# Hybrid layer: chunked attention, causal convolution, squared-ReLU MLP, gated embedding, final normalisation

A Trainium2 kernel in Tile, and a series of changes to it. Each change is traced through the code, then its result is given.

The kernel runs one layer over 17 tiles of 128 tokens: tile 0 holds the sample batches and tiles 1 to 16 the prompt. Phase A normalises the input and feeds the gated convolution, phase B projects q, k and v and calls `chunk_attention` per chunk of 64 tokens, and later phases add the output projection, the MLP and the gated embedding. Most large matmuls split fp32 operands into a high and a low part and sum three products in PSUM; ScalarE, VectorE and GpSimd handle copies, softmax, norms and convolution taps. In phase B, `VA[c]` is a transposed value tile with chunk `c` in rows 0 to 63 and, when 128 columns are transposed, chunk `c + 1` in rows 64 to 127. Tiles come from pools with a fixed number of slots per tag, and semaphores derived from each tile's reads and writes order the engines.

## The inputs

The reference program's inputs, by name, type and shape:

~~~text
x_prompt: float32 [1, 2048, 1024]
x_sample: float32 [8, 16, 1024]
p_prompt: float32 [1, 1, 2048, 256]
p_sample: float32 [1, 8, 16, 256]
cache_k: float32 [1, 8, 128, 2, 64]
cache_v: float32 [1, 8, 128, 2, 64]
state_conv: float32 [1, 8, 30, 512]
norm_mix: float32 [1, 1024]
w_in: float32 [1, 1024, 1792]
sinks: float32 [1, 8]
conv_w: float32 [1, 31, 512]
conv_b: float32 [1, 512]
ln_g: float32 [1, 512]
ln_b: float32 [1, 512]
attn_out_g: float32 [1, 512]
conv_out_g: float32 [1, 512]
w_out: float32 [1, 1024, 1024]
norm_ffn: float32 [1, 1024]
w_up: float32 [1, 1024, 4096]
w_down: float32 [1, 4096, 1024]
norm_ple: float32 [1, 1024]
w_ple_gate: float32 [1, 1024, 1024]
w_ple: float32 [1, 256, 1024]
final_norm: float32 [1024]
~~~

## The kernel

This version passes the check below.

~~~python
from contextlib import ExitStack, contextmanager
import concourse.bass as bass
import concourse.tile as tile
from concourse import mybir
from concourse.bass_utils import run_bass_kernel_spmd
from concourse.masks import make_identity
F32 = mybir.dt.float32
F32R = mybir.dt.float32r
AF = mybir.ActivationFunctionType
ALU = mybir.AluOpType
AX = mybir.AxisListType
PSUM = bass.MemoryType.PSUM
DRAM = bass.MemoryType.DRAM
P = 128
D = 1024
KD = D // P
SEQ = 2048
NPT = SEQ // P
NT = NPT + 1
DB = 8
DS = 16
CC = 512
KC = 31
HALO = KC - 1
DFF = 4096
NFF = DFF // P
PLE = 256
EPS = 1e-6
ALN = 512
CH = 64
NCHUNK = SEQ // CH
CACHE = 128
SCALE = 0.125
A_BLOCKS = [[0, 1, 2], [3, 4, 5], [6, 7, 8], [9, 10, 11], [12, 13, 14], [15, 16]]
CONV_A = [([0], (3,)), ([1, 2, 3, 4], (2, 3)), ([5, 6, 7, 8], (3,))]
CONV_LATE = [([9, 10, 11, 12], (3,)), ([13, 14, 15, 16], (3,))]
A_STEPS = {1: 4, 2: 4, 3: 3, 4: 3}
B_STEPS = (2, 1)
LATE_C = 1
BEHIND = 300
B_BLOCKS = [[0, 1, 2]] + [[1 + 2 * i, 2 + 2 * i] for i in range(1, NPT // 2)]
F_BLOCKS = [[1, 2, 3, 4], [5, 6, 7, 8], [9, 10, 11, 12], [13, 14, 15], [16, 0]]
FB = 4
GRP = 4
NW, RAW, XNB = 8, 3, 4
UPB = 3
EARLY = 7
PRE, PREO = 3000, 600
NRM, NRM2 = "avaa", "vavp"
TAILC, TAILP = 26, 28
@contextmanager
def later(tc, by):
    tc.cur_priority += by
    yield
    tc.cur_priority -= by
def hymba_layer(tc, a):
    nc = tc.nc
    ctx = ExitStack()
    with ctx:
        build(ctx, tc, nc, a)
def build(ctx, tc, nc, a):
    def col(t):
        return t * P
    def y_rows(t):
        if t == 0:
            return a["y_sample"]
        return a["y_prompt"][(t - 1) * P:t * P, :]
    dram = ctx.enter_context(tc.tile_pool(name="dram", bufs=1, space=DRAM))
    H = dram.tile([P, KD, 2, NT * P], F32, name="H")
    M = [dram.tile([P, 8, P], F32, name=f"M{t}") for t in range(NT)]
    X1 = [dram.tile([P, D], F32, name=f"X1_{t}") for t in range(NT)]
    X2 = [dram.tile([P, D], F32, name=f"X2_{t}") for t in range(NT)]
    const = ctx.enter_context(tc.tile_pool(name="const", bufs=1))
    ident = const.tile([P, P], F32, name="ident")
    make_identity(nc, ident)
    mhalf = const.tile([P, 2], F32, name="mhalf")
    nc.vector.memset(mhalf, -0.5)
    ones = const.tile([P, 2], F32, name="ones")
    nc.vector.memset(ones, 1.0)
    def rstd(out, ss, inv, w=1):
        e = nc.gpsimd
        e.tensor_scalar(out, ss, inv, EPS, ALU.mult, ALU.add)
        e.tensor_tensor(out, out, mhalf[:, 0:w], ALU.pow)
    rs1 = const.tile([P, NT], F32, name="rs1")
    vec = const.tile([P, 173], F32, name="vec")
    g_mix, g_b = vec[:, 0:8], vec[:, 8:12]
    g_attn, g_conv, g_ffn, g_ple = vec[:, 20:24], vec[:, 24:28], vec[:, 28:36], vec[:, 36:44]
    sinkp, sinks = vec[:, 44:48], vec[:, 48:49]
    cw = vec[:, 49:173].rearrange("p (j c) -> p j c", c=4)
    lnr = const.tile([P, 2, CC], F32, name="lnr")
    ors = const.tile([P, NT, 2], F32, name="ors")
    nsink = const.tile([P, 5], F32, name="nsink")
    nsinkp, nsinks = nsink[:, 0:4], nsink[:, 4:5]
    def pool(stack, name, bufs=2, side="left", space=None):
        kw = dict(space=space) if space is not None else dict(side=side)
        return stack.enter_context(tc.tile_pool(name=name, bufs=bufs, reuse_waits="tile", **kw))
    def split(hi, lo, src, eng=None):
        nc.scalar.copy(hi, src)
        (eng or nc.gpsimd).tensor_tensor(lo, src, hi.bitcast(F32), ALU.subtract)
    wpool = pool(ctx, "wpool", NW)
    def weight(src, scale=None, lo_eng=None):
        raw = wpool.tile([P, D], F32, name="raw", bufs=RAW, align_bytes=ALN)
        nc.sync.dma_start(raw, src)
        w = wpool.tile([P, 2, D], F32R, name="w", align_bytes=ALN)
        if scale is None:
            split(w[:, 0], w[:, 1], raw, lo_eng)
        else:
            nc.scalar.activation(w[:, 0], raw, AF.Copy, scale=scale)
            nc.vector.scalar_tensor_tensor(w[:, 1], raw, scale, w[:, 0].bitcast(F32), ALU.mult, ALU.subtract)
        return w
    cpool = pool(ctx, "cpool")
    psc = pool(ctx, "psc", 1, space=PSUM)
    mix = ExitStack()
    upool = pool(mix, "upool", 1)
    U = [(upool if i < 2 else cpool).tile([P, 4, HALO + 512], F32, name=f"U{i}", bufs=1) for i in range(4)]
    US = upool.tile([P, 4, DB, HALO + DS], F32, name="US", bufs=1)
    nc.gpsimd.memset(U[0][:, :, 0:HALO], 0.0)
    def conv_post(accs, off, t):
        tp = psc.tile([P, CC], F32, name="c")
        for cb in range(4):
            nc.tensor.transpose(tp[:, cb * P:(cb + 1) * P], accs[cb][:, off:off + P], ident)
        st = cpool.tile([P, 6], F32, name="st")
        mv = cpool.tile([P, 2], F32, name="mv")
        nc.vector.bn_stats(st, tp)
        nc.vector.bn_aggr(mv, st)
        rs = cpool.tile([P, 1], F32, name="lrs")
        rstd(rs, mv[:, 1:2], 1.0)
        nc.vector.scalar_tensor_tensor(tp, tp, mv[:, 0:1], lnr[:, 0], ALU.subtract, ALU.mult)
        z = cpool.tile([P, CC], F32, name="z", bufs=1)
        nc.vector.scalar_tensor_tensor(z, tp, rs, lnr[:, 1], ALU.mult, ALU.add)
        nc.scalar.activation(tp, z, AF.Tanh)
        nc.vector.scalar_tensor_tensor(z, tp, 1.0, z, ALU.add, ALU.mult)
        ss = cpool.tile([P, 1], F32, name="lss")
        nc.scalar.activation(tp, z, AF.Square, accum_out=ss)
        rstd(ors[:, t, 1:2], ss, 1.0 / CC)
        zt = psc.tile([P, CC], F32, name="c")
        for cb in range(4):
            nc.tensor.transpose(zt[:, cb * P:(cb + 1) * P], z[:, cb * P:(cb + 1) * P], ident)
        zc = cpool.tile([P, 4, P], F32, name="zc", tag="z", bufs=1)
        nc.scalar.copy(zc.rearrange("p k n -> p (k n)"), zt)
        nc.sync.dma_start(M[t][:, 4:8, :], zc)
    def conv_steps(tiles, pcb):
        n = len(tiles) * P
        c0 = (tiles[0] - 1) * P
        def shape(x):
            return x[:, 0:n].rearrange("p (b s) -> p b s", b=DB) if tiles[0] == 0 else x[:, 0:n]
        tall = [cpool.tile([P, 512], F32, name="acc", bufs=4) for _ in range(4)]
        accs = [shape(x) for x in tall]
        def view(cb, j):
            if tiles[0] == 0:
                return US[:, cb, :, j:j + DS]
            return U[c0 // 512][:, cb, c0 % 512 + j:c0 % 512 + j + n]
        own = [(cb, j) for cb in range(4) if cb not in pcb for j in range(KC)]
        per = len(own) // KC
        for j in range(KC):
            for cb in pcb:
                w_, acc = cw[:, j, cb:cb + 1], accs[cb]
                if j == 0:
                    nc.gpsimd.tensor_scalar(acc, view(cb, j), w_, g_b[:, cb:cb + 1], ALU.mult, ALU.add)
                else:
                    t = shape(cpool.tile([P, 512], F32, name="tap", align_bytes=ALN))
                    nc.scalar.activation(t, view(cb, j), AF.Copy, scale=w_)
                    nc.gpsimd.tensor_tensor(acc, acc, t, ALU.add)
            for cb, i in own[j * per:(j + 1) * per]:
                w_ = cw[:, i, cb:cb + 1]
                if i == 0:
                    pacc = shape(psc.tile([P, CC], F32, name="c"))
                    nc.vector.tensor_scalar(pacc, view(cb, i), w_, g_b[:, cb:cb + 1], ALU.mult, ALU.add)
                else:
                    nc.vector.scalar_tensor_tensor(accs[cb] if i == KC - 1 else pacc, view(cb, i), w_, pacc,
                                                   ALU.mult, ALU.add)
            yield
        for i, t in enumerate(tiles):
            conv_post(tall, i * P, t)
            yield
    def steps(gen, k, *after):
        with ExitStack() as st:
            st.enter_context(later(tc, BEHIND))
            for i in after:
                st.enter_context(tc.issue_after(i.ins))
            for _ in range(k):
                next(gen, None)
    conv_a = (x for block in CONV_A for x in conv_steps(*block))
    conv_l = (x for block in CONV_LATE for x in conv_steps(*block))
    pa = ExitStack()
    apool = pool(pa, "apool", side="right")
    psa = pool(pa, "psa", space=PSUM)
    xt_q = {}
    def load_x(t):
        xt = apool.tile([P, D], F32, name="xt", bufs=3)
        nc.sync.dma_start(xt, a["x"][t])
        xt_q[t] = xt
    w_ag = [None] * 8
    def load_w_in(i, lo_eng=None):
        return weight(a["w_in"][i].rearrange("p k n -> p (k n)"), 0.5 if 6 <= i < 10 else None, lo_eng)
    def norm_tile(t, first):
        xt = xt_q.pop(t)
        xn = apool.tile([P, D], F32, name="xn", bufs=3)
        ss = apool.tile([P, 1], F32, name="ss", bufs=4)
        nc.scalar.activation(xn, xt, AF.Square, accum_out=ss)
        rs = apool.tile([P, 1], F32, name="rs", bufs=4)
        rstd(rs, ss, 1.0 / D)
        if first:
            nc.vector.tensor_scalar(xn, xt, rs, None, ALU.mult)
        else:
            nc.scalar.activation(xn, xt, AF.Copy, scale=rs)
        return xn
    def transpose_split(dst, xns, gain, ps, tag, bufs):
        n = len(xns) * P
        for k in range(KD):
            tp = ps.tile([P, 512], F32, name=tag, bufs=bufs)
            for i, xn in enumerate(xns):
                nc.tensor.transpose(tp[:, i * P:(i + 1) * P], xn[:, k * P:(k + 1) * P], ident)
            d = dst(k)
            nc.scalar.activation(d[:, 0, 0:n], tp[:, 0:n], AF.Copy, scale=gain[:, k:k + 1])
            nc.vector.scalar_tensor_tensor(d[:, 1, 0:n], tp[:, 0:n], gain[:, k:k + 1],
                                           d[:, 0, 0:n].bitcast(F32), ALU.mult, ALU.subtract)
    def proj(ps, w, act, n):
        i = 0
        for k in range(KD):
            m = act(k)
            for wp, ap_ in ((0, 0), (0, 1), (1, 0)):
                nc.tensor.matmul(ps, w(wp, k), m[:, ap_, 0:n], start=(i == 0), stop=(i == 3 * KD - 1))
                i += 1
    for t in A_BLOCKS[0]:
        load_x(t)
    nc.sync.dma_start(vec, a["vec"])
    xns0 = [norm_tile(t, True) for t in A_BLOCKS[0]]
    w_ag[0] = load_w_in(6)
    w_ag[4] = load_w_in(10, nc.vector)
    nc.sync.dma_start(lnr, a["lnr"].partition_broadcast(P))
    nc.gpsimd.tensor_scalar(lnr, lnr, 0.5, None, ALU.mult)
    nc.vector.tensor_scalar(nsink, vec[:, 44:49], -1.0, None, ALU.mult)
    for bi, tiles in enumerate(A_BLOCKS):
        n = len(tiles) * P
        for t in tiles if bi else ():
            load_x(t)
        xns = [norm_tile(t, False) for t in tiles] if bi else xns0
        hns = [apool.tile([P, 2, 2, 384], F32R, name="hn", bufs=7, align_bytes=ALN) for _ in range(KD // 2)]
        transpose_split(lambda k: hns[k // 2][:, k % 2], xns, g_mix, psa, "tr", 3)
        for k in range(0, KD, 2):
            nc.sync.dma_start(H[:, k:k + 2, :, col(tiles[0]):col(tiles[0]) + n],
                              hns[k // 2][:, :, :, 0:n].bitcast(F32))
        if bi == 0:
            for i in (1, 5, 2, 6, 3, 7):
                w_ag[i] = load_w_in(6 + i)
            usr = apool.tile([P, D], F32, name="xt", bufs=3)[:, 0:960].rearrange("p (c b r) -> p c b r", c=4, b=DB)
            nc.sync.dma_start(usr, a["state_t"])
            for cb in range(4):
                nc.scalar.copy(US[:, cb, :, 0:HALO], usr[:, cb])
        for cb in range(4):
            pa_ = psa.tile([P, 512], F32, name="mm", bufs=4)
            proj(pa_[:, 0:n], lambda wp, k: w_ag[cb][:, wp, k * P:(k + 1) * P], lambda k: hns[k // 2][:, k % 2], n)
            pg_ = psa.tile([P, 512], F32, name="mm", bufs=4)
            proj(pg_[:, 0:n], lambda wp, k: w_ag[4 + cb][:, wp, k * P:(k + 1) * P], lambda k: hns[k // 2][:, k % 2], n)
            th = apool.tile([P, 384], F32, name="tg", bufs=2)
            ta = nc.scalar.activation(th[:, 0:n], pg_[:, 0:n], AF.Tanh, scale=0.5)
            o = 0
            if tiles[0] == 0:
                glu = nc.vector.scalar_tensor_tensor(
                    US[:, cb, :, HALO:HALO + DS], th[:, 0:P].rearrange("p (b s) -> p b s", b=DB), 1.0,
                    pa_[:, 0:P].rearrange("p (b s) -> p b s", b=DB), ALU.add, ALU.mult)
                o = P
            while o < n:
                c0 = col(tiles[0]) + o - P
                w = min(n - o, 512 - c0 % 512)
                ub, c0 = U[c0 // 512], HALO + c0 % 512
                glu = nc.vector.scalar_tensor_tensor(ub[:, cb, c0:c0 + w], th[:, o:o + w], 1.0, pa_[:, o:o + w],
                                               ALU.add, ALU.mult)
                o += w
            steps(conv_a, A_STEPS.get(bi, 0), glu, ta)
        for t in tiles:
            if t in (4, 8, 12):
                nc.gpsimd.tensor_copy(U[t // 4][:, :, 0:HALO], U[t // 4 - 1][:, :, 512:512 + HALO])
    pa.close()
    pb = ExitStack()
    psmp = ExitStack()
    spool = pool(psmp, "spool", 1, side="right")
    kn = spool.tile([P, DB, DS], F32, name="kn")
    qb = spool.tile([P, DB, 2, 4, DS], F32, name="qb")
    vtn = spool.tile([P, P], F32, name="vtn")
    bpool = pool(pb, "bpool", side="right")
    psb = pool(pb, "psb", space=PSUM)
    def load_h(tiles):
        hns = []
        for k in range(KD):
            h = bpool.tile([P, 2, 384], F32R, name="hnb", bufs=8, align_bytes=ALN)
            n = len(tiles) * P
            ld = nc.sync.dma_start(h[:, :, 0:n].bitcast(F32), H[:, k, :, col(tiles[0]):col(tiles[0]) + n])
            hns.append(h)
        return hns, ld
    wq = {}
    with later(tc, -PRE):
        hns0 = load_h(B_BLOCKS[0])
        for i in (4, 5, 0, 1, 2, 3):
            wq[i] = load_w_in(i, nc.vector if i in (4, 0, 2) else None)
    VA = {}
    def softmax(pl, sps, nk, npair, negs, sk):
        mx = pl.tile([P, 4], F32, name="mx")
        g = npair // len(sps)
        for i, s in enumerate(sps):
            nc.vector.tensor_reduce(mx[:, i * g:(i + 1) * g], s, AX.X, ALU.max)
        nm = pl.tile([P, 4], F32, name="nm")
        nc.vector.scalar_tensor_tensor(nm[:, 0:npair], mx[:, 0:npair], -SCALE, negs, ALU.mult, ALU.min)
        pr_ = pl.tile([P, 4, 192], F32, name="pr")
        den = pl.tile([P, 4], F32, name="den")
        for i in range(npair):
            nc.scalar.activation(pr_[:, i, 0:nk], sps[i // g][:, i % g, :], AF.Exp,
                                 bias=nm[:, i:i + 1], scale=SCALE, accum_out=den[:, i:i + 1])
        es = pl.tile([P, 4], F32, name="es")
        nc.vector.tensor_tensor(es[:, 0:npair], nm[:, 0:npair], sk, ALU.add)
        ex = nc.scalar.activation(es[:, 0:npair], es[:, 0:npair], AF.Exp)
        nc.vector.tensor_tensor(den[:, 0:npair], den[:, 0:npair], es[:, 0:npair], ALU.add)
        rc = pl.tile([P, 4], F32, name="rc")
        return pr_, rc, (nc.vector.reciprocal(rc[:, 0:npair], den[:, 0:npair]), ex)
    def chunk_attention(c, qt, qi, kt, mta, moff):
        npv = min(c, 2) * CH
        nk = npv + CH
        k0 = P + qi * CH - npv
        sps = []
        for kv in range(2):
            s = psb.tile([P, 512], F32, name="s")
            sv = s[:, 0:384].rearrange("p (g n) -> p g n", g=2)
            for p in range(2):
                nc.tensor.matmul(sv[:, p, 0:nk],
                                 qt[kv * 64:(kv + 1) * 64, qi, 2 * p:2 * p + 2].rearrange("p j q -> p (j q)"),
                                 kt[kv * 64:(kv + 1) * 64, k0:k0 + nk], start=True, stop=True)
            sps.append(sv[:, :, 0:nk])
        pr_, rc, last = softmax(bpool, sps, nk, 4, nsinkp, sinkp)
        for i in range(4):
            pv, ri = pr_[:, i, 0:nk], rc[:, i:i + 1]
            e_ = (NRM2 if c >= TAILC else NRM)[i]
            if e_ == 'a':
                nc.scalar.activation(pv, pv, AF.Copy, scale=ri)
            else:
                (nc.gpsimd if e_ == 'p' else nc.vector).tensor_scalar(pv, pv, ri, None, ALU.mult)
        pts = []
        if npv:
            t1 = psb.tile([P, 512], F32, name="pt")
            for i in range(4):
                nc.tensor.transpose(t1[0:npv, i * P:(i + 1) * P], pr_[:, i, 0:npv], ident)
            p1 = bpool.tile([P, 4, P], F32, name="p1")
            nc.scalar.copy(p1[0:npv], t1[0:npv, :].rearrange("p (i r) -> p i r", i=4))
            pts.append((p1, VA[c - npv // CH], npv))
        t2 = psb.tile([P, 512], F32, name="pt")
        for i in range(4):
            nc.tensor.transpose(t2[0:CH, i * P:(i + 1) * P], pr_[:, i, npv:nk], ident)
        p2 = bpool.tile([P, 4, P], F32, name="p2")
        (nc.vector.tensor_copy if c >= TAILP else nc.scalar.copy)(p2[0:CH], t2[0:CH, :].rearrange("p (i r) -> p i r", i=4))
        pts.append((p2, VA[c], CH))
        o = psb.tile([P, 512], F32, name="o", bufs=1)
        for j, (pp, va, n) in enumerate(pts):
            for kv in range(2):
                nc.tensor.matmul(o[kv * 64:(kv + 1) * 64, kv * 256:(kv + 1) * 256], va[0:n, kv * 64:(kv + 1) * 64],
                                 pp[0:n, 2 * kv:2 * kv + 2].rearrange("k i r -> k (i r)"),
                                 start=(j == 0), stop=(j == len(pts) - 1))
        for kv in range(2):
            hv = slice(kv * 64, (kv + 1) * 64)
            nc.scalar.copy(mta[hv, :, moff:moff + CH],
                           o[hv, kv * 256:(kv + 1) * 256].rearrange("p (j q) -> p j q", j=4))
        return last
    mts = spool.tile([P, 4, P], F32, name="mts")
    def sample_batch(b):
        vc = bpool.tile([P, P], F32, name="vc")
        nc.sync.dma_start(vc, a["cache_vt"][:, b])
        ks = bpool.tile([P, CACHE + DS], F32, name="ks")
        nc.sync.dma_start(ks[:, 0:CACHE], a["cache_kt"][:, b])
        nc.scalar.copy(ks[:, CACHE:CACHE + DS], kn[:, b])
        tp = psb.tile([P, 512], F32, name="pt")
        nc.tensor.transpose(tp[0:DS, 0:P], vtn[:, b * DS:(b + 1) * DS], ident)
        vn = bpool.tile([P, P], F32, name="vn")
        nc.scalar.copy(vn[0:DS], tp[0:DS, 0:P])
        s = psb.tile([P, 512], F32, name="s")
        nc.tensor.matmul(s[:, 0:CACHE + DS], qb[:, b].rearrange("p v j s -> p (v j s)"), ks, start=True, stop=True)
        pr_, rc, _ = softmax(bpool, [s[:, 0:CACHE + DS].rearrange("p (g n) -> p g n", g=1)], CACHE + DS, 1,
                          nsinks, sinks)
        tp = psb.tile([P, 512], F32, name="pt")
        nc.tensor.transpose(tp[:, 0:P], pr_[:, 0, 0:CACHE], ident)
        nc.tensor.transpose(tp[0:DS, P:2 * P], pr_[:, 0, CACHE:CACHE + DS], ident)
        p1 = bpool.tile([P, 4, P], F32, name="p1")
        nc.scalar.copy(p1[:, 0, :], tp[:, 0:P])
        nc.scalar.copy(p1[0:DS, 1, :], tp[0:DS, P:2 * P])
        o = psb.tile([P, 512], F32, name="o", bufs=1)
        nc.tensor.matmul(o[:, 0:P], p1[:, 0, :], vc, start=True, stop=False)
        nc.tensor.matmul(o[:, 0:P], p1[0:DS, 1, :], vn[0:DS], start=False, stop=True)
        on = bpool.tile([P, P], F32, name="on")
        nc.vector.tensor_scalar(on, o[:, 0:P], rc[:, 0:1], None, ALU.mult)
        ot = psb.tile([P, 512], F32, name="pt")
        nc.tensor.transpose(ot[:, 0:P], on, ident)
        for kv in range(2):
            nc.scalar.copy(
                mts[kv * 64:(kv + 1) * 64, :, b * DS:(b + 1) * DS],
                ot[kv * 64:(kv + 1) * 64, kv * 64:(kv + 1) * 64].rearrange("p (j s) -> p j s", j=4))
    def attn_stat(t, mta):
        sq = psb.tile([P, 512], F32, name="pt").rearrange("p (j n) -> p j n", j=4)
        nc.scalar.activation(sq, mta, AF.Square)
        sr = bpool.tile([P, P], F32, name="sra", bufs=1)
        nc.vector.tensor_reduce(sr, sq.rearrange("p j n -> p n j"), AX.X, ALU.add)
        st = psb.tile([P, 512], F32, name="pt")
        nc.tensor.matmul(st[:, 0:1], sr, ones[:, 0:1], start=True, stop=True)
        nc.vector.tensor_scalar(ors[:, t, 0:1], st[:, 0:1], 1.0 / CC, EPS, ALU.mult, ALU.add)
        nc.gpsimd.tensor_tensor(ors[:, t, 0:1], ors[:, t, 0:1], mhalf[:, 0:1], ALU.pow)
    nc.gpsimd.memset(qb, 0.0)
    for bi, tiles in enumerate(B_BLOCKS):
        n = len(tiles) * P
        hns, ld = load_h(tiles) if bi else hns0
        o = P if tiles[0] == 0 else 0
        pos = col(tiles[0]) + o - P
        qt = bpool.tile([P, 4, 4, CH], F32, name="qt")
        kt_n = bpool.tile([P, P + 256], F32, name="kt")
        vt_n = bpool.tile([P, CH + 256], F32, name="vt")
        if pos:
            nc.scalar.copy(kt_n[:, 0:P], kt[:, 256:256 + P])
            nc.scalar.copy(vt_n[:, 0:CH], vt[:, 256:256 + CH])
        kt, vt = kt_n, vt_n
        for i in (4, 5, 0, 1, 2, 3):
            ps = psb.tile([P, 512], F32, name="mm")
            proj(ps[:, 0:n], lambda wp, k: wq[i][:, wp, k * P:(k + 1) * P], lambda k: hns[k], n)
            src = ps[:, o:n]
            if i < 4:
                dst = qt[:, :, i, :]
                src = src.rearrange("p (c q) -> p c q", q=CH)
            elif i == 4:
                dst = kt[:, P:P + 256]
            else:
                dst = vt[:, CH:CH + 256]
            nc.scalar.copy(dst, src)
            if o:
                src = ps[:, 0:P].rearrange("p (b s) -> p b s", b=DB)
                if i == 4:
                    nc.vector.tensor_copy(kn, src)
                elif i == 5:
                    nc.vector.tensor_copy(vtn, ps[:, 0:P])
                else:
                    for kv in range(2):
                        hf_ = slice(kv * 64, (kv + 1) * 64)
                        nc.vector.tensor_copy(qb[hf_, :, kv, i, :], src[hf_])
        if o:
            nc.sync.dma_start(a["new_k_sample"].rearrange("p (b s) -> p b s", b=DB), kn)
            nc.sync.dma_start(a["new_v_sample"], vtn)
        n -= o
        c0 = pos // CH
        nch = n // CH
        for c in range(max(c0 - 1, 0), c0 + nch):
            w = P if c < c0 + nch - 1 else CH
            tp = psb.tile([P, 512], F32, name="pt")
            nc.tensor.transpose(tp[0:w, 0:P], vt[:, CH + (c - c0) * CH:CH + (c - c0) * CH + w], ident)
            va = bpool.tile([P, P], F32, name="va", bufs=5)
            nc.scalar.copy(va[0:w, :], tp[0:w, 0:P])
            VA[c] = va
        if bi == len(B_BLOCKS) - 1:
            nc.sync.dma_start(a["new_v_prompt"], vt[:, CH + P:CH + 256])
            nc.sync.dma_start(a["new_k_prompt"], kt[:, 256:256 + P])
        if bi == 3:
            nc.sync.dma_start(a["new_conv_sample"], US[:, :, :, DS:DS + HALO])
            nc.sync.dma_start(a["new_conv_prompt"], U[3][:, :, 512:512 + HALO])
        for i in range(nch):
            if i % 2 == 0:
                mta = bpool.tile([P, 4, P], F32, name="mta")
            late = chunk_attention(c0 + i, qt, i, kt, mta, i % 2 * CH)
            steps(conv_a, B_STEPS[i % 2], *late)
            if i == 1:
                sample_batch(bi)
            if i % 2:
                nc.sync.dma_start(M[1 + (c0 + i) // 2][:, 0:4, :], mta)
                attn_stat(1 + (c0 + i) // 2, mta)
    nc.sync.dma_start(M[0][:, 0:4, :], mts)
    attn_stat(0, mts)
    wo = [None] * KD
    def load_wo():
        for k in range(KD):
            g = g_attn[:, k:k + 1] if k < 4 else g_conv[:, k - 4:k - 3]
            wo[k] = weight(a["w_out"][k * P:(k + 1) * P, :], g)
    with later(tc, -PREO), tc.issue_after(ld.ins):
        load_wo()
    def residual(t, nh, xt, acc, h, ss):
        xs = xt[:, nh * 512:(nh + 1) * 512]
        nc.vector.scalar_tensor_tensor(xs, acc, ors[:, t, h:h + 1], xs, ALU.mult, ALU.add)
        if h:
            nc.scalar.activation(acc, xs, AF.Square, accum_out=ss[:, nh:nh + 1])
    def c_end(t, xt, ss):
        nc.sync.dma_start(X1[t], xt)
        nc.gpsimd.tensor_tensor(ss[:, 0:1], ss[:, 0:1], ss[:, 1:2], ALU.add)
        rstd(rs1[:, t:t + 1], ss[:, 0:1], 1.0 / D)
    def c_tile(t, ps_, mt, xt, ms, acct):
        nc.sync.dma_start(mt, M[t])
        nc.sync.dma_start(xt, a["x"][t])
        for i, m in enumerate(ms):
            split(m[:, 0], m[:, 1], mt[:, 2 * i:2 * i + 2])
        ss = cpool.tile([P, 2], F32, name="oss")
        for nh in range(2):
            for h in range(2):
                ps = ps_.tile([P, 512], F32, name="acc", **acct)
                i = 0
                for k in range(4 * h, 4 * h + 4):
                    for ap_, wp in ((0, 0), (0, 1), (1, 0)):
                        nc.tensor.matmul(ps, ms[k // 2][:, ap_, k % 2, :], wo[k][:, wp, nh * 512:(nh + 1) * 512],
                                         start=(i == 0), stop=(i == 11))
                        i += 1
                residual(t, nh, xt, ps, h, ss)
        c_end(t, xt, ss)
    C_EARLY = F_BLOCKS[0] + F_BLOCKS[1] + [0]
    for i, t in enumerate(C_EARLY[:EARLY]):
        if i % 2 == 0:
            xe = upool.tile([P, 2, D], F32, name="xe", tag=f"U{i // 2 % 2}", bufs=1)
        c_tile(t, psb, upool.tile([P, 8, P], F32, name="mte", tag="US", bufs=1), xe[:, i % 2],
               [bpool.tile([P, 2, 2, P], F32R, name="mse", tag="hnb", bufs=8, align_bytes=ALN) for _ in range(4)],
               dict(tag="mm"))
    pb.close()
    mix.close()
    pfl = ExitStack()
    hpool = pool(pfl, "hpool", 1)
    pc = ExitStack()
    opool = pool(pc, "opool", side="right")
    ps2 = pool(pc, "ps2", space=PSUM)
    hfs = {}
    def mlp_front(bi, ps, tag, bufs):
        tiles = F_BLOCKS[bi]
        hf = hpool.tile([P, KD, 2, FB * P], F32R, name="hf", align_bytes=ALN)
        hfs[bi] = hf
        xns = []
        for t in tiles:
            xn = hpool.tile([P, D], F32, name="xnf", bufs=XNB)
            nc.sync.dma_start(xn, X1[t])
            nc.vector.tensor_scalar(xn, xn, rs1[:, t:t + 1], None, ALU.mult)
            xns.append(xn)
        transpose_split(lambda k: hf[:, k, :, 0:len(tiles) * P], xns, g_ffn, ps, tag, bufs)
    for t in C_EARLY[EARLY:]:
        c_tile(t, ps2, opool.tile([P, 8, P], F32, name="mt"), opool.tile([P, D], F32, name="xc"),
               [opool.tile([P, 2, 2, P], F32R, name="ms", bufs=8, align_bytes=ALN) for _ in range(4)], dict(bufs=4))
        if t == F_BLOCKS[1][-1]:
            mlp_front(0, ps2, "sp", 2)
    pc.close()
    psmp.close()
    pf = ExitStack()
    fpool = pool(pf, "fpool", side="right")
    psf = pool(pf, "psf", 4, space=PSUM)
    def up_ps(name):
        return psf.tile([P, 512], F32, name=name, tag="up", bufs=UPB)
    def c_late_front(t):
        mt = hpool.tile([P, 8, P], F32, name="mtl", tag="xnf", bufs=XNB)
        xt = hpool.tile([P, D], F32, name="xcl", tag="xnf", bufs=XNB)
        nc.sync.dma_start(mt, M[t])
        nc.sync.dma_start(xt, a["x"][t])
        ms = []
        for h in range(2):
            m = fpool.tile([P, 2, 4, P], F32R, name="msl", tag="ht", bufs=GRP + 2, align_bytes=ALN)
            split(m[:, 0], m[:, 1], mt[:, 4 * h:4 * h + 4])
            ms.append(m)
        return xt, ms
    def c_late_half(t, h, xt, ms, ss):
        pd = [psf.tile([P, 512], F32, name="accl", tag="d") for _ in range(2)]
        i = 0
        for k in range(4):
            for ap_, wp in ((0, 0), (0, 1), (1, 0)):
                for nh in range(2):
                    nc.tensor.matmul(pd[nh], ms[h][:, ap_, k, :], wo[4 * h + k][:, wp, nh * 512:(nh + 1) * 512],
                                     start=(i == 0), stop=(i == 11))
                i += 1
        for nh in range(2):
            residual(t, nh, xt, pd[nh], h, ss)
    def c_late(tiles):
        load_wo()
        for i in range(0, len(tiles), 2):
            pair = [(t, *c_late_front(t), fpool.tile([P, 2], F32, name="osl", bufs=3)) for t in tiles[i:i + 2]]
            for h in range(2):
                for t, xt, ms, ss in pair:
                    c_late_half(t, h, xt, ms, ss)
            for t, xt, ms, ss in pair:
                c_end(t, xt, ss)
    def ple_front(t):
        x2 = fpool.tile([P, D], F32, name="x2", tag="accf", bufs=FB)
        nc.sync.dma_start(x2, X2[t])
        pe = cpool.tile([P, PLE], F32, name="pe", tag="acc", bufs=4)
        nc.sync.dma_start(pe, a["pt"][t])
        xn = hpool.tile([P, D], F32, name="xng", tag="xnf", bufs=XNB)
        ss = fpool.tile([P, 1], F32, name="fss", bufs=3)
        nc.scalar.activation(xn, x2, AF.Square, accum_out=ss)
        rs = fpool.tile([P, 1], F32, name="frs", bufs=3)
        rstd(rs, ss, 1.0 / D)
        nc.vector.tensor_scalar(xn, x2, rs, None, ALU.mult)
        xg = [fpool.tile([P, D], F32R, name="xg", tag="ht", bufs=GRP + 2, align_bytes=ALN) for _ in range(2)]
        xp = cpool.tile([P, 2, PLE], F32R, name="xp", tag="tap", align_bytes=ALN)
        split(xp[:, 0], xp[:, 1], pe)
        for q, nk in ((0, 4), (4, 4)):
            tp = up_ps("tr")
            for i in range(nk):
                nc.tensor.transpose(tp[:, i * P:(i + 1) * P], xn[:, (q + i) * P:(q + i + 1) * P], ident)
            sl = slice(q * P, (q + nk) * P)
            nc.scalar.copy(xg[0][:, sl], tp[:, 0:nk * P])
            nc.vector.tensor_tensor(xg[1][:, sl], tp[:, 0:nk * P], xg[0][:, sl].bitcast(F32), ALU.subtract)
        return x2, xg, xp
    order = [t for b in F_BLOCKS for t in b]
    wg, fr = [], {}
    fn = cpool.tile([P, D], F32, name="fn", tag="U2", bufs=1)
    nc.sync.dma_start(fn, a["final_norm"].partition_broadcast(P))
    def ple_start():
        wgh = hpool.tile([P, FB, 2, D], F32R, name="wgh", tag="hf", align_bytes=ALN)
        with later(tc, -PRE):
            for k in range(KD + 2):
                src = a["w_ple_gate"][k * P:(k + 1) * P, :] if k < KD else a["w_ple"][(k - KD) * P:(k - KD + 1) * P, :]
                g = g_ple[:, k:k + 1] if k < KD else 0.5
                if k < 5 or k == KD + 1:
                    w = weight(src, g)
                else:
                    w = wgh[:, k - 5]
                    raw = wpool.tile([P, D], F32, name="raw", bufs=RAW, align_bytes=ALN)
                    nc.sync.dma_start(raw, src)
                    nc.scalar.activation(w[:, 0], raw, AF.Copy, scale=g)
                    nc.vector.scalar_tensor_tensor(w[:, 1], raw, g, w[:, 0].bitcast(F32), ALU.mult, ALU.subtract)
                wg.append(w)
        fr[0] = ple_front(order[0])
    for bi, tiles in enumerate(F_BLOCKS):
        n = len(tiles) * P
        hf = hfs.pop(bi)
        accs = []
        for t in tiles:
            acc = fpool.tile([P, D], F32, name="accf", bufs=FB)
            nc.sync.dma_start(acc, X1[t])
            accs.append(acc)
        for g in range(NFF // GRP):
            last = g == NFF // GRP - 1
            if last and bi == LATE_C:
                c_late([t for b in F_BLOCKS[bi + 1:] for t in b if t])
            hts, wds = [], []
            for f in range(g * GRP, (g + 1) * GRP):
                wu = weight(a["w_up"][f].rearrange("p k n -> p (k n)"))
                wd = weight(a["w_down"][f * P:(f + 1) * P, :], None, nc.vector if f % 4 >= len(tiles) else None)
                wds.append(wd)
                ht = fpool.tile([P, 2, FB * P], F32R, name="ht", bufs=GRP + 2, align_bytes=ALN)
                hts.append(ht)
                ps = up_ps("up")
                proj(ps[:, 0:n], lambda wp, k: wu[:, wp, k * P:(k + 1) * P], lambda k: hf[:, k], n)
                r = fpool.tile([P, 512], F32, name="relu", bufs=2)
                nc.scalar.activation(r[:, 0:n], ps[:, 0:n], AF.Relu)
                sq = nc.scalar.activation(ht[:, 0, 0:n], r[:, 0:n], AF.Square)
                nc.vector.scalar_tensor_tensor(ps[:, 0:n], ps[:, 0:n], 0.0, r[:, 0:n], ALU.max, ALU.mult)
                hs = nc.vector.tensor_tensor(ht[:, 1, 0:n], ps[:, 0:n], ht[:, 0, 0:n].bitcast(F32), ALU.subtract)
                if f % 2:
                    steps(conv_l, 1, hs, sq)
            if last:
                if bi + 1 < len(F_BLOCKS):
                    mlp_front(bi + 1, psf, "up", UPB)
                else:
                    ple_start()
            for i, t in enumerate(tiles):
                pd = [psf.tile([P, 512], F32, name="d") for _ in range(2)]
                j = 0
                for f in range(GRP):
                    for hp, wp in ((0, 0), (0, 1), (1, 0)):
                        for nh in range(2):
                            nc.tensor.matmul(pd[nh], hts[f][:, hp, i * P:(i + 1) * P],
                                             wds[f][:, wp, nh * 512:(nh + 1) * 512],
                                             start=(j == 0), stop=(j == 3 * GRP - 1))
                        j += 1
                for nh in range(2):
                    xs = accs[i][:, nh * 512:(nh + 1) * 512]
                    ad = nc.vector.tensor_tensor(xs, pd[nh], xs, ALU.add)
                steps(conv_l, 1, ad, sq)
        for i, t in enumerate(tiles):
            nc.sync.dma_start(X2[t], accs[i])
    def ple_back(t, x2, xg, xp):
        ss = fpool.tile([P, 2], F32, name="gss", bufs=2)
        rs = fpool.tile([P, 2], F32, name="grs", bufs=2)
        yt = hpool.tile([P, D], F32, name="yt", tag="xnf", bufs=XNB)
        h0, h1 = slice(0, 512), slice(512, 1024)
        for nh, ns in enumerate((h0, h1)):
            pg = psf.tile([P, 512], F32, name="pg", tag="d")
            i = 0
            for k in range(KD):
                for ap_, wp in ((0, 0), (0, 1), (1, 0)):
                    nc.tensor.matmul(pg, xg[ap_][:, k * P:(k + 1) * P], wg[k][:, wp, ns],
                                     start=(i == 0), stop=(i == 3 * KD - 1))
                    i += 1
            pq = psf.tile([P, 512], F32, name="pq", tag="d")
            i = 0
            for k in range(2):
                for ap_, wp in ((0, 0), (0, 1), (1, 0)):
                    nc.tensor.matmul(pq, xp[:, ap_, k * P:(k + 1) * P], wg[KD + k][:, wp, ns],
                                     start=(i == 0), stop=(i == 5))
                    i += 1
            th = fpool.tile([P, 512], F32, name="thg", tag="relu", bufs=2)
            nc.scalar.activation(th, pg, AF.Tanh, scale=0.5)
            nc.vector.scalar_tensor_tensor(th, th, 1.0, pq, ALU.add, ALU.mult)
            nc.vector.tensor_tensor(x2[:, ns], x2[:, ns], th, ALU.add)
            nc.scalar.activation(th, x2[:, ns], AF.Square, accum_out=ss[:, nh:nh + 1])
            if nh == 0:
                nc.gpsimd.tensor_scalar(rs[:, 0:1], ss[:, 0:1], 1.0 / D, EPS, ALU.mult, ALU.add)
                nc.gpsimd.tensor_tensor(yt[:, h0], x2[:, h0], fn[:, h0], ALU.mult)
        nc.gpsimd.tensor_scalar(rs[:, 1:2], ss[:, 1:2], 1.0 / D, rs[:, 0:1], ALU.mult, ALU.add)
        nc.gpsimd.tensor_tensor(rs[:, 1:2], rs[:, 1:2], mhalf[:, 0:1], ALU.pow)
        nc.vector.scalar_tensor_tensor(yt[:, h1], x2[:, h1], rs[:, 1:2], fn[:, h1], ALU.mult, ALU.mult)
        nc.scalar.activation(yt[:, h0], yt[:, h0], AF.Copy, scale=rs[:, 1:2])
        for ns in (h0, h1):
            nc.sync.dma_start(y_rows(t)[:, ns], yt[:, ns])
    for i, t in enumerate(order):
        if i + 1 < NT:
            fr[i + 1] = ple_front(order[i + 1])
        ple_back(t, *fr.pop(i))
    pf.close()
    pfl.close()
_OUTS = [
    ("y_prompt", (SEQ, D)),
    ("y_sample", (DB * DS, D)),
    ("new_k_prompt", (P, CACHE)),
    ("new_v_prompt", (P, CACHE)),
    ("new_conv_prompt", (P, 4, HALO)),
    ("new_k_sample", (P, DB * DS)),
    ("new_v_sample", (P, DB * DS)),
    ("new_conv_sample", (P, 4, DB, HALO)),
]
def layout_in(inputs):
    import numpy as np
    g = {k: np.asarray(v) for k, v in inputs.items()}
    c = np.ascontiguousarray
    def cols(v):
        return v.reshape(-1, P).T
    def heads(v):
        return v.reshape(2, 4, 64, -1).transpose(1, 0, 2, 3).reshape(512, -1)
    w_in, w_out, sinks = g["w_in"][0], g["w_out"][0], g["sinks"][0]
    vec = np.concatenate([
        cols(g["norm_mix"][0]), cols(g["conv_b"][0]), cols(g["ln_g"][0]), cols(g["ln_b"][0]),
        heads(g["attn_out_g"][0]).reshape(4, P).T, cols(g["conv_out_g"][0]),
        cols(g["norm_ffn"][0]), cols(g["norm_ple"][0]),
        np.repeat(sinks.reshape(4, 2).T, 64, axis=0), np.repeat(sinks, 16)[:, None],
        g["conv_w"][0].reshape(KC * 4, P).T,
    ], axis=1)
    return {
        "x": c(np.concatenate([g["x_sample"].reshape(1, P, D), g["x_prompt"].reshape(NPT, P, D)])),
        "pt": c(np.concatenate([g["p_sample"].reshape(1, P, 2, P), g["p_prompt"].reshape(NPT, P, 2, P)])
                .transpose(0, 3, 2, 1)).reshape(NT, P, PLE),
        "vec": c(vec),
        "w_in": c(np.concatenate([heads(w_in[:, 0:512].T).T, w_in[:, 512:]], axis=1)
                  .reshape(KD, P, 14, P).transpose(2, 1, 0, 3)),
        "state_t": c(g["state_conv"][0].reshape(DB, HALO, 4, P).transpose(3, 2, 0, 1)),
        "cache_kt": c(g["cache_k"][0].reshape(DB, CACHE, P).transpose(2, 0, 1)),
        "cache_vt": c(g["cache_v"][0].reshape(DB, CACHE, P).transpose(1, 0, 2)),
        "w_out": c(np.concatenate([heads(w_out[0:512]), w_out[512:]])),
        "w_up": c(g["w_up"][0].reshape(KD, P, NFF, P).transpose(2, 1, 0, 3)),
        "w_down": c(g["w_down"][0]),
        "lnr": c(np.stack([g["ln_g"][0].reshape(-1), g["ln_b"][0].reshape(-1)])),
        "w_ple_gate": c(g["w_ple_gate"][0]),
        "w_ple": c(g["w_ple"][0]),
        "final_norm": c(g["final_norm"]),
    }
def layout_out(o):
    return (
        o["y_prompt"].reshape(1, SEQ, D),
        o["y_sample"].reshape(DB, DS, D),
        o["new_k_prompt"].T.reshape(1, 1, CACHE, 2, 64),
        o["new_v_prompt"].T.reshape(1, 1, CACHE, 2, 64),
        o["new_conv_prompt"].transpose(2, 1, 0).reshape(1, 1, HALO, CC),
        o["new_k_sample"].T.reshape(1, DB, DS, 2, 64),
        o["new_v_sample"].T.reshape(1, DB, DS, 2, 64),
        o["new_conv_sample"].transpose(2, 3, 1, 0).reshape(1, DB, HALO, CC),
    )
def kernel(**inputs):
    import numpy as np
    import concourse.bacc as bacc
    nc = bacc.Bacc("TRN2", target_bir_lowering=False, num_devices=1)
    arrays, aps = {}, {}
    for name, arr in layout_in(inputs).items():
        arrays["in_" + name] = arr
        aps[name] = nc.dram_tensor("in_" + name, arr.shape, mybir.dt.from_np(arr.dtype), kind="ExternalInput").ap()
    for name, shape in _OUTS:
        aps[name] = nc.dram_tensor("out_" + name, shape, F32, kind="ExternalOutput").ap()
    with tile.TileContext(nc, schedule_with_timeline_sim=True) as tc:
        hymba_layer(tc, aps)
    r = run_bass_kernel_spmd(nc, [arrays], core_ids=[0])
    got = layout_out({name: np.asarray(r.results[0]["out_" + name]) for name, _ in _OUTS})
    return tuple(np.ascontiguousarray(v) for v in got)
~~~

## The check

Each version is built for the chip and then run in the instruction-level simulator with its race detector on. The run must end, and the outputs must be finite and agree with the reference within bounds. A version can fail by a data race (a PSUM bank conflict among them), a semaphore race, a deadlock, NaN or inf, wrong values, a read of memory that it has not written, or a refusal by the build. The simulator fills memory that was never written with NaN and refuses most reads of bytes that still belong to an earlier tile. Tile gives a tile its slot at its first write; tiles of one tag take their slots in the order in which the code first writes them, while other ready work may be reordered; a deadlock over slots is found when the kernel is built.

## Change 1, to the kernel above

~~~diff
--- before.py
+++ after.py
@@ -295,7 +295,7 @@
         for i in (4, 5, 0, 1, 2, 3):
             wq[i] = load_w_in(i, nc.vector if i in (4, 0, 2) else None)
     VA = {}
-    def softmax(pl, sps, nk, npair, negs, sk):
+    def softmax(pl, sps, nk, npair, negs, sk, off=0):
         mx = pl.tile([P, 4], F32, name="mx")
         g = npair // len(sps)
         for i, s in enumerate(sps):
@@ -305,7 +305,7 @@
         pr_ = pl.tile([P, 4, 192], F32, name="pr")
         den = pl.tile([P, 4], F32, name="den")
         for i in range(npair):
-            nc.scalar.activation(pr_[:, i, 0:nk], sps[i // g][:, i % g, :], AF.Exp,
+            nc.scalar.activation(pr_[:, i, off:off + nk], sps[i // g][:, i % g, :], AF.Exp,
                                  bias=nm[:, i:i + 1], scale=SCALE, accum_out=den[:, i:i + 1])
         es = pl.tile([P, 4], F32, name="es")
         nc.vector.tensor_tensor(es[:, 0:npair], nm[:, 0:npair], sk, ALU.add)
@@ -326,38 +326,45 @@
                                  qt[kv * 64:(kv + 1) * 64, qi, 2 * p:2 * p + 2].rearrange("p j q -> p (j q)"),
                                  kt[kv * 64:(kv + 1) * 64, k0:k0 + nk], start=True, stop=True)
             sps.append(sv[:, :, 0:nk])
-        pr_, rc, last = softmax(bpool, sps, nk, 4, nsinkp, sinkp)
+        pr_, rc, last = softmax(bpool, sps, nk, 4, nsinkp, sinkp, P - npv if npv else 0)
+        if 0 < npv < P:
+            nc.gpsimd.memset(pr_[:, :, 0:P - npv], 0.0)
+        npv = P if npv else 0
+        nk = npv + CH
+        own = bpool.tile([P, 4, CH], F32, name="own")
         for i in range(4):
-            pv, ri = pr_[:, i, 0:nk], rc[:, i:i + 1]
-            e_ = (NRM2 if c >= TAILC else NRM)[i]
-            if e_ == 'a':
-                nc.scalar.activation(pv, pv, AF.Copy, scale=ri)
-            else:
-                (nc.gpsimd if e_ == 'p' else nc.vector).tensor_scalar(pv, pv, ri, None, ALU.mult)
-        pts = []
+            ri = rc[:, i:i + 1]
+            nc.vector.tensor_scalar(own[:, i], pr_[:, i, npv:nk], ri, None, ALU.mult)
+            if npv:
+                pv = pr_[:, i, 0:npv]
+                e_ = (NRM2 if c >= TAILC else NRM)[i]
+                if e_ == 'a':
+                    nc.scalar.activation(pv, pv, AF.Copy, scale=ri)
+                else:
+                    (nc.gpsimd if e_ == 'p' else nc.vector).tensor_scalar(pv, pv, ri, None, ALU.mult)
         if npv:
             t1 = psb.tile([P, 512], F32, name="pt")
             for i in range(4):
                 nc.tensor.transpose(t1[0:npv, i * P:(i + 1) * P], pr_[:, i, 0:npv], ident)
             p1 = bpool.tile([P, 4, P], F32, name="p1")
             nc.scalar.copy(p1[0:npv], t1[0:npv, :].rearrange("p (i r) -> p i r", i=4))
-            pts.append((p1, VA[c - npv // CH], npv))
         t2 = psb.tile([P, 512], F32, name="pt")
-        for i in range(4):
-            nc.tensor.transpose(t2[0:CH, i * P:(i + 1) * P], pr_[:, i, npv:nk], ident)
-        p2 = bpool.tile([P, 4, P], F32, name="p2")
-        (nc.vector.tensor_copy if c >= TAILP else nc.scalar.copy)(p2[0:CH], t2[0:CH, :].rearrange("p (i r) -> p i r", i=4))
-        pts.append((p2, VA[c], CH))
-        o = psb.tile([P, 512], F32, name="o", bufs=1)
-        for j, (pp, va, n) in enumerate(pts):
+        for kv in range(2):
+            nc.tensor.transpose(t2[:, kv * P:(kv + 1) * P], own[:, 2 * kv:2 * kv + 2].rearrange("p i n -> p (i n)"), ident)
+        p2 = bpool.tile([P, 2, P], F32, name="p2")
+        (nc.vector.tensor_copy if c >= TAILP else nc.scalar.copy)(p2, t2[:, 0:2 * P].rearrange("p (i r) -> p i r", i=2))
+        os_ = [psb.tile([P, 512], F32, name="o", bufs=1), psb.tile([P, 512], F32, name="o2", tag="pt")]
+        for i, o in enumerate(os_):
+            for kv in range(2) if npv else ():
+                nc.tensor.matmul(o[kv * 64:(kv + 1) * 64, 0:P], VA[c - npv // CH][0:npv, kv * 64:(kv + 1) * 64],
+                                 p1[0:npv, 2 * kv + i], start=True, stop=False)
+        for i, o in enumerate(os_):
+            rows = slice(i * CH, (i + 1) * CH)
             for kv in range(2):
-                nc.tensor.matmul(o[kv * 64:(kv + 1) * 64, kv * 256:(kv + 1) * 256], va[0:n, kv * 64:(kv + 1) * 64],
-                                 pp[0:n, 2 * kv:2 * kv + 2].rearrange("k i r -> k (i r)"),
-                                 start=(j == 0), stop=(j == len(pts) - 1))
-        for kv in range(2):
-            hv = slice(kv * 64, (kv + 1) * 64)
-            nc.scalar.copy(mta[hv, :, moff:moff + CH],
-                           o[hv, kv * 256:(kv + 1) * 256].rearrange("p (j q) -> p j q", j=4))
+                nc.tensor.matmul(o[kv * 64:(kv + 1) * 64, 0:P], VA[c - i][rows, kv * 64:(kv + 1) * 64], p2[rows, kv],
+                                 start=(npv == 0), stop=True)
+        for i, o in enumerate(os_):
+            nc.scalar.copy(mta[:, 2 * i:2 * i + 2, moff:moff + CH], o[:, 0:P].rearrange("p (j q) -> p j q", j=2))
         return last
     mts = spool.tile([P, 4, P], F32, name="mts")
     def sample_batch(b):
@@ -412,6 +419,8 @@
         if pos:
             nc.scalar.copy(kt_n[:, 0:P], kt[:, 256:256 + P])
             nc.scalar.copy(vt_n[:, 0:CH], vt[:, 256:256 + CH])
+        else:
+            nc.gpsimd.memset(vt_n[:, 0:CH], 0.0)
         kt, vt = kt_n, vt_n
         for i in (4, 5, 0, 1, 2, 3):
             ps = psb.tile([P, 512], F32, name="mm")
@@ -441,7 +450,7 @@
         n -= o
         c0 = pos // CH
         nch = n // CH
-        for c in range(max(c0 - 1, 0), c0 + nch):
+        for c in range(c0 - 1, c0 + nch):
             w = P if c < c0 + nch - 1 else CH
             tp = psb.tile([P, 512], F32, name="pt")
             nc.tensor.transpose(tp[0:w, 0:P], vt[:, CH + (c - c0) * CH:CH + (c - c0) * CH + w], ident)
~~~

The change pads the earlier keys of `chunk_attention` to 128 columns, transposes the chunk's own probabilities in pairs through `own`, accumulates into two PSUM tiles, and adds a zero-led `VA[-1]`. Two things are to be checked: whether the slots of tags `pt` and `va` can always be freed with `o2` in `pt`, and whether `VA[c - i][rows]` holds chunk `c`'s values for both halves of `p2`.

Tag `pt` has two slots; each chunk writes `t1` (from `c` 1 on), `t2` and `o2` there, and SBUF copies free them. Tag `va` has five. The first block fills them with `VA[-1]` to `VA[3]`; the next writes `VA[3]` to `VA[7]`. Last readers of the first five are chunks 1, 2, 3, 4 and 3. So four slots come free before chunk 4, and only `VA[7]` waits on chunk 4, for `VA[2]`, its `tp` holding one `pt` slot. The other carries chunk 4's `t1`, `t2` and `o2` in turn; they need `VA[2]`, `VA[3]` and `VA[4]`, all written. The earlier-key matmuls then release `VA[2]`. Each later block repeats this four chunks on.

`VA[c]` holds chunk `c` in rows 0 to 63. Each `VA[c - 1]` that a block reads has `w` equal to `P`, so its rows 64 to 127 also hold chunk `c`, `VA[-1]` included. Both halves of `p2` meet the right values. Rows 0 to 63 sum into `o` and rows 64 to 127 into `o2`, two 2 KiB banks, so the two row halves never share one.

Verdict: it passes the check.

Result: the version passed the check.

## Change 2, on top of change 1

This one passes the check and is taken as given; some later changes start from it.

~~~diff
--- before.py
+++ after.py
@@ -356,7 +356,7 @@
         os_ = [psb.tile([P, 512], F32, name="o", bufs=1), psb.tile([P, 512], F32, name="o2", tag="pt")]
         for i, o in enumerate(os_):
             for kv in range(2) if npv else ():
-                nc.tensor.matmul(o[kv * 64:(kv + 1) * 64, 0:P], VA[c - npv // CH][0:npv, kv * 64:(kv + 1) * 64],
+                nc.tensor.matmul(o[kv * 64:(kv + 1) * 64, 0:P], VA[c - 2][0:npv, kv * 64:(kv + 1) * 64],
                                  p1[0:npv, 2 * kv + i], start=True, stop=False)
         for i, o in enumerate(os_):
             rows = slice(i * CH, (i + 1) * CH)
~~~

## Change 3, on top of change 2

~~~diff
--- before.py
+++ after.py
@@ -295,7 +295,7 @@
         for i in (4, 5, 0, 1, 2, 3):
             wq[i] = load_w_in(i, nc.vector if i in (4, 0, 2) else None)
     VA = {}
-    def softmax(pl, sps, nk, npair, negs, sk, off=0):
+    def softmax(pl, sps, nk, npair, negs, sk):
         mx = pl.tile([P, 4], F32, name="mx")
         g = npair // len(sps)
         for i, s in enumerate(sps):
@@ -305,7 +305,7 @@
         pr_ = pl.tile([P, 4, 192], F32, name="pr")
         den = pl.tile([P, 4], F32, name="den")
         for i in range(npair):
-            nc.scalar.activation(pr_[:, i, off:off + nk], sps[i // g][:, i % g, :], AF.Exp,
+            nc.scalar.activation(pr_[:, i, 0:nk], sps[i // g][:, i % g, :], AF.Exp,
                                  bias=nm[:, i:i + 1], scale=SCALE, accum_out=den[:, i:i + 1])
         es = pl.tile([P, 4], F32, name="es")
         nc.vector.tensor_tensor(es[:, 0:npair], nm[:, 0:npair], sk, ALU.add)
@@ -326,11 +326,7 @@
                                  qt[kv * 64:(kv + 1) * 64, qi, 2 * p:2 * p + 2].rearrange("p j q -> p (j q)"),
                                  kt[kv * 64:(kv + 1) * 64, k0:k0 + nk], start=True, stop=True)
             sps.append(sv[:, :, 0:nk])
-        pr_, rc, last = softmax(bpool, sps, nk, 4, nsinkp, sinkp, P - npv if npv else 0)
-        if 0 < npv < P:
-            nc.gpsimd.memset(pr_[:, :, 0:P - npv], 0.0)
-        npv = P if npv else 0
-        nk = npv + CH
+        pr_, rc, last = softmax(bpool, sps, nk, 4, nsinkp, sinkp)
         own = bpool.tile([P, 4, CH], F32, name="own")
         for i in range(4):
             ri = rc[:, i:i + 1]
@@ -353,18 +349,21 @@
             nc.tensor.transpose(t2[:, kv * P:(kv + 1) * P], own[:, 2 * kv:2 * kv + 2].rearrange("p i n -> p (i n)"), ident)
         p2 = bpool.tile([P, 2, P], F32, name="p2")
         (nc.vector.tensor_copy if c >= TAILP else nc.scalar.copy)(p2, t2[:, 0:2 * P].rearrange("p (i r) -> p i r", i=2))
-        os_ = [psb.tile([P, 512], F32, name="o", bufs=1), psb.tile([P, 512], F32, name="o2", tag="pt")]
-        for i, o in enumerate(os_):
-            for kv in range(2) if npv else ():
-                nc.tensor.matmul(o[kv * 64:(kv + 1) * 64, 0:P], VA[c - 2][0:npv, kv * 64:(kv + 1) * 64],
-                                 p1[0:npv, 2 * kv + i], start=True, stop=False)
-        for i, o in enumerate(os_):
+        o = psb.tile([P, 512], F32, name="o", bufs=1)
+        for kv in range(2) if npv else ():
+            nc.tensor.matmul(o[kv * 64:(kv + 1) * 64, kv * 256:(kv + 1) * 256],
+                             VA[c - npv // CH][0:npv, kv * 64:(kv + 1) * 64],
+                             p1[0:npv, 2 * kv:2 * kv + 2].rearrange("k i r -> k (i r)"), start=True, stop=False)
+        for i in range(2):
             rows = slice(i * CH, (i + 1) * CH)
             for kv in range(2):
-                nc.tensor.matmul(o[kv * 64:(kv + 1) * 64, 0:P], VA[c - i][rows, kv * 64:(kv + 1) * 64], p2[rows, kv],
+                nc.tensor.matmul(o[kv * 64:(kv + 1) * 64, (2 * kv + i) * P:(2 * kv + i + 1) * P],
+                                 VA[c - i][rows, kv * 64:(kv + 1) * 64], p2[rows, kv],
                                  start=(npv == 0), stop=True)
-        for i, o in enumerate(os_):
-            nc.scalar.copy(mta[:, 2 * i:2 * i + 2, moff:moff + CH], o[:, 0:P].rearrange("p (j q) -> p j q", j=2))
+        for kv in range(2):
+            hv = slice(kv * 64, (kv + 1) * 64)
+            nc.scalar.copy(mta[hv, :, moff:moff + CH],
+                           o[hv, kv * 256:(kv + 1) * 256].rearrange("p (j q) -> p j q", j=4))
         return last
     mts = spool.tile([P, 4, P], F32, name="mts")
     def sample_batch(b):
~~~

The change removes the padding of `pr_`, restores the index `VA[c - npv // CH]`, and gathers both row halves of `p2` into one PSUM tile `o`. Two things are to be checked: whether matmuls from partitions 0 to 63 and 64 to 127 may share the bank of `o` and keep its sums, and whether `VA[c - npv // CH][0:npv]` matches the keys in `p1` at `c` equal to 1.

`o` is `[P, 512]` in fp32, 2 KiB per partition, which is one bank. At `c` equal to 0, `npv` is 0 and the row-half loop writes first. For `i` 0 and `kv` 0 the stationary operand is `VA[0]` at rows 0 to 63, and the output is `o[0:64]`, columns 0 to 127. For `i` 1 and `kv` 0 it is `VA[-1]` at rows 64 to 127, and the output is `o[0:64]`, columns 128 to 255. One matmul, into `o[64:128]`, stands between. Both take the same `p2`, and neither reads what the other writes.

Both contract 64 rows into 64 columns: row tiles 0 and 64 of one tiling mode. The Trainium skill's PSUM page says that such writes into one bank and quadrant collide from 4 fp32 columns up; here there are 128.

The index holds: at `c` equal to 1, `npv` is 64 and `k0` is 128, so `p1` carries chunk 0's keys and `VA[0][0:64]` chunk 0's values. The collision at chunk 0 remains.

Verdict: it fails with a data race.

Result: the version failed with a data race.

~~~text
PsumBankConflict: PSUM bank conflict (core 0): PE WRITE(o_2670) and the earlier PE WRITE(o_2670) both use PSUM bank 7, partitions 0-31, and nothing orders them: the earlier instruction is PE instruction #1493 and engine PE is only synchronized with PE instructions through #1482. PSUM collision: two Tensor Engine matmuls from different row tiles (stationary operands at SBUF partitions 0 and 64, tiling mode 64x64) write the same PSUM bank quadrant (partitions 0-63 and 0-63) without ordering. The PE array runs different row tiles of one tiling mode concurrently; on trn2 this is NRT error 1004 (PSUM_COLLISION) at 4 or more fp32 columns per matmul and silently wrong sums at 1-2 columns. Order the two with a semaphore wait, or put them on different banks. (neuron-cc's scheduler fences such pairs, in a pass concourse does not run; Tile serializes the accesses to each PSUM bank.)
[cut]
~~~

## Change 4, to the kernel above

~~~diff
--- before.py
+++ after.py
@@ -334,26 +334,28 @@
                 nc.scalar.activation(pv, pv, AF.Copy, scale=ri)
             else:
                 (nc.gpsimd if e_ == 'p' else nc.vector).tensor_scalar(pv, pv, ri, None, ALU.mult)
-        pts = []
         if npv:
             t1 = psb.tile([P, 512], F32, name="pt")
             for i in range(4):
                 nc.tensor.transpose(t1[0:npv, i * P:(i + 1) * P], pr_[:, i, 0:npv], ident)
             p1 = bpool.tile([P, 4, P], F32, name="p1")
             nc.scalar.copy(p1[0:npv], t1[0:npv, :].rearrange("p (i r) -> p i r", i=4))
-            pts.append((p1, VA[c - npv // CH], npv))
         t2 = psb.tile([P, 512], F32, name="pt")
-        for i in range(4):
-            nc.tensor.transpose(t2[0:CH, i * P:(i + 1) * P], pr_[:, i, npv:nk], ident)
-        p2 = bpool.tile([P, 4, P], F32, name="p2")
-        (nc.vector.tensor_copy if c >= TAILP else nc.scalar.copy)(p2[0:CH], t2[0:CH, :].rearrange("p (i r) -> p i r", i=4))
-        pts.append((p2, VA[c], CH))
+        for kv in range(2):
+            nc.tensor.transpose(t2[:, kv * P:(kv + 1) * P], pr_[:, 2 * kv:2 * kv + 2, npv:nk], ident)
+        p2 = bpool.tile([P, 2, P], F32, name="p2")
+        (nc.vector.tensor_copy if c >= TAILP else nc.scalar.copy)(p2, t2[:, 0:2 * P].rearrange("p (i r) -> p i r", i=2))
         o = psb.tile([P, 512], F32, name="o", bufs=1)
-        for j, (pp, va, n) in enumerate(pts):
+        for kv in range(2) if npv else ():
+            nc.tensor.matmul(o[kv * 64:(kv + 1) * 64, kv * 256:(kv + 1) * 256],
+                             VA[c - npv // CH][0:npv, kv * 64:(kv + 1) * 64],
+                             p1[0:npv, 2 * kv:2 * kv + 2].rearrange("k i r -> k (i r)"), start=True, stop=False)
+        for i in range(2):
+            rows = slice(i * CH, (i + 1) * CH)
             for kv in range(2):
-                nc.tensor.matmul(o[kv * 64:(kv + 1) * 64, kv * 256:(kv + 1) * 256], va[0:n, kv * 64:(kv + 1) * 64],
-                                 pp[0:n, 2 * kv:2 * kv + 2].rearrange("k i r -> k (i r)"),
-                                 start=(j == 0), stop=(j == len(pts) - 1))
+                nc.tensor.matmul(o[kv * 64:(kv + 1) * 64, (2 * kv + i) * P:(2 * kv + i + 1) * P],
+                                 VA[c - i][rows, kv * 64:(kv + 1) * 64], p2[rows, kv],
+                                 start=(npv == 0), stop=True)
         for kv in range(2):
             hv = slice(kv * 64, (kv + 1) * 64)
             nc.scalar.copy(mta[hv, :, moff:moff + CH],
@@ -412,6 +414,8 @@
         if pos:
             nc.scalar.copy(kt_n[:, 0:P], kt[:, 256:256 + P])
             nc.scalar.copy(vt_n[:, 0:CH], vt[:, 256:256 + CH])
+        else:
+            nc.gpsimd.memset(vt_n[:, 0:CH], 0.0)
         kt, vt = kt_n, vt_n
         for i in (4, 5, 0, 1, 2, 3):
             ps = psb.tile([P, 512], F32, name="mm")
@@ -441,7 +445,7 @@
         n -= o
         c0 = pos // CH
         nch = n // CH
-        for c in range(max(c0 - 1, 0), c0 + nch):
+        for c in range(c0 - 1, c0 + nch):
             w = P if c < c0 + nch - 1 else CH
             tp = psb.tile([P, 512], F32, name="pt")
             nc.tensor.transpose(tp[0:w, 0:P], vt[:, CH + (c - c0) * CH:CH + (c - c0) * CH + w], ident)
~~~

The change transposes the chunk's own probabilities two at a time straight from `pr_`, multiplies them by row halves into one `o`, and adds a zero-led `VA[-1]`. Two things are to be checked: whether `nc.tensor.transpose` accepts `pr_[:, 2 * kv:2 * kv + 2, npv:nk]` as its input, and whether matmuls from both row halves of `p2` may share the bank of `o`.

`pr_` is `[P, 4, 192]`. At the first call `c` is 0, `npv` is 0 and `nk` is 64, so `pr_[:, 2 * kv:2 * kv + 2, npv:nk]` is two runs of 64 columns that start 192 apart. The Trainium skill's TensorE page gives a transpose as `in.T @ identity` and a matmul as `lhsT.T @ rhs`, so the data is the stationary operand. That operand is a [K, M] pattern: partitions and one free dimension. These two dimensions would merge only if the outer step equalled the inner length, and 192 is not 64. Elsewhere the operand does merge: `qt` under `"p j q -> p (j q)"` steps 64 over runs of 64. The call is refused while the program is being built.

The second place holds another fault. Rows 0 to 63 and rows 64 to 127 of `p2` feed 64-row tiles that write the same partitions of `o`, which is one 2 KiB bank, 128 columns each. That collision belongs to a run, and the build stops at the transpose before any run begins.

Verdict: the build refuses it.

Result: the version was refused by the build.

~~~text
AssertionError: matmul: the stationary operand (lhsT) lowers to [[768, 128], [192, 2], [1, 64]], which must be a [K, M] pattern with exactly one free dimension (got 3 dims including the partition dim); slice or rearrange lhsT so its free dims merge (the compiler back end: "RHS AP can only have one free dimension")
  line 772, in kernel: hymba_layer(tc, aps)
  line 60, in hymba_layer: build(ctx, tc, nc, a)
  line 464, in build: late = chunk_attention(c0 + i, qt, i, kt, mta, i % 2 * CH)
  line 345, in chunk_attention: nc.tensor.transpose(t2[:, kv * P:(kv + 1) * P], pr_[:, 2 * kv:2 * kv + 2, npv:nk], ident)
~~~

## Change 5, on top of change 2

~~~diff
--- before.py
+++ after.py
@@ -305,7 +305,7 @@
         pr_ = pl.tile([P, 4, 192], F32, name="pr")
         den = pl.tile([P, 4], F32, name="den")
         for i in range(npair):
-            nc.scalar.activation(pr_[:, i, off:off + nk], sps[i // g][:, i % g, :], AF.Exp,
+            nc.scalar.activation(pr_[:, i, 0:nk], sps[i // g][:, i % g, :], AF.Exp,
                                  bias=nm[:, i:i + 1], scale=SCALE, accum_out=den[:, i:i + 1])
         es = pl.tile([P, 4], F32, name="es")
         nc.vector.tensor_tensor(es[:, 0:npair], nm[:, 0:npair], sk, ALU.add)
~~~

The change makes the Exp in `softmax` write `pr_` from column 0, while the parameter `off`, the memset and the later reads stay. Two things are to be checked: whether at `c` equal to 1 every column read as `pr_[:, i, npv:nk]` has been written, and whether the memset of `pr_[:, :, 0:P - npv]` covers only columns that hold no probabilities.

At `c` equal to 1, `npv` is 64 and `nk` is 128, and `softmax` is called with `P - npv`, so `off` is 64. The Exp now writes `pr_[:, i, 0:nk]`, columns 0 to 127, and the memset writes columns 0 to 63. Then `npv = P if npv else 0` makes `npv` 128, and `nk` becomes 192. `nc.vector.tensor_scalar(own[:, i], pr_[:, i, npv:nk], ri, None, ALU.mult)` reads columns 128 to 191, which neither write reached. Chunk 0 wrote only columns 0 to 63 of its own `pr_`, and `bpool` opens on the right side after `pa.close()` frees `apool` there, so those bytes are left from earlier use. The simulator refuses this read, and a chip would take stale bytes as probabilities.

The memset is a second fault. Columns 0 to 63 now hold chunk 0's probabilities, and it sets them to zero; columns 64 to 127 hold chunk 1's own and pass for earlier keys. Wrong values show only when outputs are compared after a run, and the read ends the run first.

Verdict: it reads memory that it has not written, or goes out of bounds.

Result: the version read memory that it had not written, or went out of bounds.

~~~text
RuntimeError: Attempt to read data for sbuf tensor pr_2705 (id: 289) accessed memory that's potentially conflicting with
  - hn_1736 (line 239, 
~~~

## Change 6, on top of change 2

~~~diff
--- before.py
+++ after.py
@@ -326,11 +326,7 @@
                                  qt[kv * 64:(kv + 1) * 64, qi, 2 * p:2 * p + 2].rearrange("p j q -> p (j q)"),
                                  kt[kv * 64:(kv + 1) * 64, k0:k0 + nk], start=True, stop=True)
             sps.append(sv[:, :, 0:nk])
-        pr_, rc, last = softmax(bpool, sps, nk, 4, nsinkp, sinkp, P - npv if npv else 0)
-        if 0 < npv < P:
-            nc.gpsimd.memset(pr_[:, :, 0:P - npv], 0.0)
-        npv = P if npv else 0
-        nk = npv + CH
+        pr_, rc, last = softmax(bpool, sps, nk, 4, nsinkp, sinkp)
         own = bpool.tile([P, 4, CH], F32, name="own")
         for i in range(4):
             ri = rc[:, i:i + 1]
~~~

The change calls `softmax` without an offset and removes the memset of `pr_` and the reassignments of `npv` and `nk`, keeping the index `VA[c - 2]`. Two things are to be checked: whether `VA[c - 2][0:npv]` holds the values of the keys in `p1` for every `c`, and whether the columns of `pr_` read into `own` are the chunk's own probabilities.

From `c` 2 on, `npv` is 128, and `VA[c - 2][0:npv]` holds chunks `c - 2` and `c - 1`, which are the keys in `p1`. At `c` 1, `npv` stays 64. `p1` rows 0 to 63 carry chunk 0's keys, but rows 0 to 63 of `VA[-1]` come from the zeroed `vt_n[:, 0:CH]`. Chunk 0's share is lost, a fault in the values.

`own` reads columns `npv:nk`: 0 to 63, 64 to 127 or 128 to 191 for `c` 0, 1 and above. The Exp put the chunk's own probabilities there.

The shorter contraction decides earlier. At `c` 1 the earlier-key matmul into `o2[0:64, 0:P]` uses partitions 0 to 63; four matmuls later the own-key matmul into the same columns uses partitions 64 to 127. `p2` and `VA[0]`, its inputs, do not depend on the first. They are row tiles 0 and 64 of one mode, and the Trainium skill's PSUM page says that such writes to one bank and quadrant collide. This occurs during the run; values are compared after it.

Verdict: it fails with a data race.

Result: the version failed with a data race.

~~~text
PsumBankConflict: PSUM bank conflict (core 0): PE WRITE(o2_2739) and the earlier PE WRITE(o2_2739) both use PSUM bank 4, partitions 0-31, and nothing orders them: the earlier instruction is PE instruction #1528 and engine PE is only synchronized with PE instructions through #1516. PSUM collision: two Tensor Engine matmuls from different row tiles (stationary operands at SBUF partitions 0 and 64, tiling mode 64x64) write the same PSUM bank quadrant (partitions 0-63 and 0-63) without ordering. The PE array runs different row tiles of one tiling mode concurrently; on trn2 this is NRT error 1004 (PSUM_COLLISION) at 4 or more fp32 columns per matmul and silently wrong sums at 1-2 columns. Order the two with a semaphore wait, or put them on different banks. (neuron-cc's scheduler fences such pairs, in a pass concourse does not run; Tile serializes the accesses to each PSUM bank.)
[cut]
~~~
